# A change to a kernel

A Trainium2 kernel in raw Bass. Each change is traced through the code before it is run; then its result is given, and at the end why.

## The inputs

From the reference program:

~~~python
D_MODEL = 1024
BATCH = 1
SEQ = 256
DEPTH = 2
GRID_W = 64
MEM_LEN = 256
HEAD_DIM = 64
Q_BLOCK = 128
ROPE_THETA = 10000.0
LN_EPS = 1e-5
RMS_EPS = 1e-6
NA_HEADS = 4
NA_ROWS = 8
NA_COLS = 16
GQA_HEADS = 8
GQA_KV_HEADS = 2
GQA_GROUP = GQA_HEADS // GQA_KV_HEADS
MLA_HEADS = 4
MLA_Q_RANK = 256
MLA_KV_RANK = 128
MLA_NOPE = 64
MLA_ROPE = 32
MLA_V = 64
N_BRANCH = 3
A_WIDTH = NA_HEADS * HEAD_DIM
B_WIDTH = GQA_HEADS * HEAD_DIM
C_WIDTH = MLA_HEADS * MLA_V
IN_SPLITS = (A_WIDTH, A_WIDTH, A_WIDTH,
             B_WIDTH, GQA_KV_HEADS * HEAD_DIM, GQA_KV_HEADS * HEAD_DIM,
             MLA_Q_RANK, MLA_KV_RANK, MLA_ROPE,
             N_BRANCH * D_MODEL)
IN_COLS = sum(IN_SPLITS)
MEM_HEADS = 4
MEM_HEAD_DIM = D_MODEL // MEM_HEADS
D_FF = ((8 * D_MODEL // 3 + 127) // 128) * 128
N_EXPERTS = 8
TOP_K = 2
N_DENSE = (DEPTH + 1) // 2
N_MOE = DEPTH // 2
ALPHA = (2 * DEPTH) ** 0.25
BETA = (8 * DEPTH) ** -0.25
ROT_DIM = HEAD_DIM // 4
ROPE_THETA_2 = 500000.0
def setup_inputs(seed=0):
    out = dict(first_inputs(seed))
    for name, value in second_inputs(seed + 1).items():
        if name != "x":
            out[name + "_2"] = value
    return out
def setup_inputs(seed=0):
    import zlib
    import numpy as np
    out = dict(_drawn_inputs(seed))
    spreads = {}
    factors = {'na_rpb': 2.678,
     'gqa_q_norm': 7.368,
     'gqa_k_norm': 7.962,
     'mla_q_norm': 4.23,
     'mla_kv_norm': 3.431,
     'qk_norm_g_2': 3.703,
     'diff_subln_g_2': 4.268}
    for name, (base, spread) in spreads.items():
        noise = np.random.default_rng([zlib.crc32(name.encode()), seed]).standard_normal(out[name].shape)
        drawn = base * np.exp(spread * noise) if base else spread * noise
        out[name] = jnp.asarray(drawn.astype(out[name].dtype))
    for name, factor in factors.items():
        out[name] = (out[name] * factor).astype(out[name].dtype)
    return out
~~~

## The kernel

This version passes the check below. Parts that the changes do not touch are left out, as marked.

~~~python
from contextlib import ExitStack
import numpy as np
import concourse.bass as bass
from concourse import mybir
F32, F32R, BF16 = mybir.dt.float32, mybir.dt.float32r, mybir.dt.bfloat16
I32, U32 = mybir.dt.int32, mybir.dt.uint32
ALU, ACT, AX = mybir.AluOpType, mybir.ActivationFunctionType, mybir.AxisListType
P = 128
SEQ, D = 256, 1024
NT = SEQ // P
KT = D // P
CH = 512
DEPTH = 2
ALPHA = (2 * DEPTH) ** 0.25
NEG = -1.0e30
GONE = -3.0e38
GRID_W, NA_ROWS, NA_COLS = 64, 8, 16
ROWS = SEQ // GRID_W
NA_HEADS, GQA_HEADS, GQA_KV, MLA_HEADS, MEM_HEADS, HD = 4, 8, 2, 4, 4, 64
NOPE, ROPE_C, VC = 64, 32, 64
QR, KVR = 256, 128
DFF = 2816
HCH = CH // 2
NFF = DFF // HCH
EXPERTS = 8
GATES = 3 * D
AQ, AK, AV = 0, 256, 512
BQ, BK, BV = 768, 1280, 1408
# ... lines 29 to 31 left out
IDX_HEADS, TOPK = 8, 64
ROT2 = 16
class Chain:
    def __init__(self, eng, sem, seen):
        self.eng, self.sem, self.n, self.seen = eng, sem, 0, seen
    def wait(self, *tokens):
        for t in tokens:
            if t is None:
                continue
            sem, value = t
            if isinstance(value, int) and value <= self.seen.get(id(sem), 0):
                continue
            if isinstance(value, int):
                self.seen[id(sem)] = value
            self.eng.wait_ge(sem, value)
    def last(self):
        return (self.sem, self.n) if self.n else None
    def run(self, fn, *args, after=(), **kw):
        self.wait(*after, self.last())
        fn(*args, **kw).then_inc(self.sem, 1)
        self.n += 1
        return self.last()
    def mark(self, ins):
        ins.then_inc(self.sem, 1)
        self.n += 1
        return self.last()
def program(nc, A, C, out, stop=None):
    ctx = ExitStack()
    with ctx:
        def sb(name, shape, dt=F32):
            return ctx.enter_context(nc.sbuf_tensor(name, shape, dt))
        def sem(name):
            return ctx.enter_context(nc.semaphore(name))
        rawg = sb("raw_gu", [P, KT, CH])
        rawd = sb("raw_down", [P, 2, D])
        wh = sb("w_hi", [P, 2, KT, CH], F32R)
        wl = sb("w_lo", [P, 2, KT, CH], F32R)
        dh = sb("down_hi", [P, 2, D], F32R)
        dl = sb("down_lo", [P, 2, D], F32R)
        xh = sb("xT_hi", [P, KT, SEQ], F32R)
        xl = sb("xT_lo", [P, KT, SEQ], F32R)
        hh = sb("hiddenT_hi", [P, 2, SEQ], F32R)
        hl = sb("hiddenT_lo", [P, 2, SEQ], F32R)
        H = sb("residual", [P, NT, D])
        U = sb("token_scratch", [P, NT, D])
        Z = sb("projected", [P, NT, MAIN2])
        G = sb("gates", [P, NT, GATES])
        S = sb("scratch", [P, 5120])
        pb = sb("row_params", [P, 768])
        ident = sb("ident", [P, P])
        cmask = sb("causal", [P, NT, SEQ])
        ropeb = sb("rope_b", [P, NT, 2, HD])
        ropec = sb("rope_c", [P, NT, 2, ROPE_C])
# ... lines 85 to 87 left out
        st = sb("stats", [P, NT, 2, 6])
        mv = sb("mean_var", [P, NT, 2])
        ss = sb("sums", [P, 64])
        rs = sb("rstd", [P, 64])
        zb = sb("zeros", [P, CH], BF16)
        lam = sb("lambda", [P, 8])
        rh, rl = sb("router_hi", [P, KT, EXPERTS], F32R), sb("router_lo", [P, KT, EXPERTS], F32R)
        gt = pb[:, 256:256 + NT * EXPERTS * NFF].rearrange("p (t n) -> p t n", t=NT)
        rw = pb[:, 448:448 + KT * EXPERTS].rearrange("p (k e) -> p k e", e=EXPERTS)
        lg = sb("router_stats", [P, 8, 8])
        iota = sb("expert_numbers", [P, EXPERTS])
        pos = sb("positions", [P, NT], I32)
        invf = sb("inverse_frequencies", [P, ROT2 // 2])
        QKT = S[:, 0:2048].rearrange("p (b k n) -> p b k n", b=2, k=2)
        SM = S[:, 2048:3072].rearrange("p (b t n) -> p b t n", b=2, t=2)
        PR = S[:, 3072:4096].rearrange("p (b t n) -> p b t n", b=2, t=2)
        PT = S[:, 4096:5120].rearrange("p (b k n) -> p b k n", b=2, k=2)
        SG = S[:, 2048:2560].rearrange("p (t n) -> p t n", t=2)
        HB = S[:, 2560:3072].rearrange("p (t n) -> p t n", t=2)
        GR, BR = S[:, 0:D], S[:, D:2 * D]
        nab = rawd[:, :, :].rearrange("p t (h n) -> p t h n", n=SEQ)
        ISC = rawd[:, 0, 0:NT * SEQ].rearrange("p (t n) -> p t n", t=NT)
        SEL = rawd[:, 1, 0:NT * SEQ].rearrange("p (t n) -> p t n", t=NT)
        bank = [ctx.enter_context(nc.psum_tensor(f"bank{i}", [P, CH], F32)) for i in range(8)]
        def halves(b):
            return bank[b][:, :].rearrange("p (a n) -> p a n", a=2)
        s_ld, s_ldd = sem("w_loaded"), sem("down_loaded")
        s_hi, s_lo, s_hid, s_lod = sem("w_hi_cut"), sem("w_lo_cut"), sem("down_hi_cut"), sem("down_lo_cut")
        s_mm, s_ev = sem("product_done"), sem("product_read")
        s_si, s_tr, s_hth, s_htl, s_dn = sem("silu"), sem("hidden_turned"), sem("hiddenT_hi_cut"), sem(
            "hiddenT_lo_cut"), sem("down_done")
        s_out = sem("stored")
        s_snap = sem("snap")
        small = [sem(f"small{i}") for i in range(8)]
        SP = Chain(nc.sync, sem("sp"), {})
        PE = Chain(nc.tensor, sem("pe"), {})
        DV = Chain(nc.vector, sem("dve"), {})
        AC = Chain(nc.scalar, sem("act"), {})
        PO = Chain(nc.gpsimd, sem("pool"), {})
        V, T, K, Q, Y = nc.vector, nc.tensor, nc.scalar, nc.gpsimd, nc.sync
# ... lines 128 to 131 left out
        c.step = 0
        c.loads = 0
# ... lines 134 to 138 left out
        c.smallv = [0] * 8
        def at_least(chain, s, value):
            if isinstance(value, int):
                if value > 0:
                    chain.wait((s, value))
            else:
                chain.eng.wait_ge(s, value)
        def small_loads(pairs, after=()):
            k = c.small % 8
            PO.wait(*after, (small[k], c.smallv[k]) if c.smallv[k] else None)
            for dst, src in pairs:
                Q.dma_start(dst, src, allow_slow_non_contiguous=True).then_inc(small[k], 16)
            c.smallv[k] += 16 * len(pairs)
            c.small += 1
            return (small[k], c.smallv[k])
        def load_step(srcs, n=None):
            s = c.loads if n is None else n
            at_least(SP, s_lo, 2 * s)
            for dst, src in srcs:
                Y.dma_start(dst, src).then_inc(s_ld, 16)
            if n is None:
                c.more[s] = c.more.get(s - 1, c.more_last) + len(srcs) - 2
                c.more_last = c.more[s]
                c.loads += 1
        def linear_loads(w, c0, width):
            v = w.rearrange("(k p) n -> p k n", p=P)
            load_step([(rawg[:, 4 * u:4 * u + 4, 0:width], v[:, 4 * u:4 * u + 4, c0:c0 + width])
                       for u in range(2)])
        def cut(s, par, width=CH, at=None):
            more = 16 * c.more.get(s if at is None else at, c.more_last)
            for u in range(2):
                src = rawg[:, 4 * u:4 * u + 4, 0:width]
                hi = wh[:, par, 4 * u:4 * u + 4, 0:width]
                at_least(AC, s_ld, 32 * (s + 1) + more)
                at_least(AC, s_mm, 2 * (s - 1))
                K.copy(hi, src).then_inc(s_hi, 1)
                at_least(DV, s_hi, 2 * s + u + 1)
                V.tensor_tensor(wl[:, par, 4 * u:4 * u + 4, 0:width], src, hi.bitcast(F32),
                                ALU.subtract).then_inc(s_lo, 1)
        def three(acc, xk, wk, t, start, stop):
            (ah, al), (bh, bl) = xk, wk
            tok = slice(t * P, (t + 1) * P)
            T.matmul(acc, ah[:, tok], bh, start=start, stop=False)
            T.matmul(acc, ah[:, tok], bl, start=False, stop=False)
            return T.matmul(acc, al[:, tok], bh, start=False, stop=stop)
        def multiply(s, par, width=CH, groups=None):
# ... lines 185 to 195 left out
        def linear(n, evac, widths=None, next_width=CH, groups=None, last=False):
            base = c.step
            PE.wait(products_read())
            def one(i, j):
                s = base + i
                par = (base + j) % 2
                w_next = CH
                if isinstance(i, int):
                    w_next = widths[i + 1] if widths and i + 1 < n else (next_width if i + 1 == n else CH)
                if not (last and isinstance(i, int) and i == n - 1):
                    cut(s + 1, 1 - par, w_next, at=base + j + 1)
                multiply(s, par, widths[i] if widths and isinstance(i, int) else CH, groups)
                for t in range(NT):
                    evac(i, t, (s_mm, 2 * s + t + 1))
            pairs = (n - 2) // 2 if n >= 6 else 0
            if pairs:
                with nc.Fori(0, pairs) as r:
                    for j in range(2):
                        one(r * 2 + j, j)
                forget()
            for i in range(2 * pairs, n):
                one(i, i)
            c.step += n
        def products_read():
            return (s_ev, 2 * c.step)
        def forget():
            for e in engines:
                e.seen.clear()
        def turn(src, gain=None, after=()):
            done = {}
            PE.wait(*after)
            for r in range(KT // 2):
                b = 6 + r % 2
                for kk in range(2):
                    k = 2 * r + kk
                    for t in range(NT):
                        PE.wait(done.get(r - 2))
                        i = T.transpose(bank[b][:, kk * SEQ + t * P:kk * SEQ + (t + 1) * P],
                                        src[:, t, k * P:(k + 1) * P], ident[:, :])
                turned = PE.mark(i)
                if gain is None:
                    hi = AC.run(K.copy, xh[:, 2 * r:2 * r + 2, :], halves(b), after=[turned])
                    done[r] = DV.run(V.tensor_tensor, xl[:, 2 * r:2 * r + 2, :], halves(b),
                                     xh[:, 2 * r:2 * r + 2, :].bitcast(F32), ALU.subtract, after=[hi])
                else:
                    for k in (2 * r, 2 * r + 1):
                        hi = AC.run(K.activation, xh[:, k, :], halves(b)[:, k - 2 * r, :], ACT.Copy,
                                    scale=gain[:, k:k + 1], after=[turned])
                    for k in (2 * r, 2 * r + 1):
                        done[r] = DV.run(V.scalar_tensor_tensor, xl[:, k, :], halves(b)[:, k - 2 * r, :],
                                         gain[:, k:k + 1], xh[:, k, :].bitcast(F32), ALU.mult,
                                         ALU.subtract, after=[hi])
            return done[KT // 2 - 1]
        def ffn_loads(s, wa, wg, cc):
            load_step([(rawg[:, :, m * HCH:(m + 1) * HCH],
                        w.rearrange("(k p) n -> p k n", p=P)[:, :, bass.ds(cc * HCH, HCH)])
                       for m, w in enumerate((wa, wg))], n=s)
        def ffn_all_loads(wa, wg):
            if len(wa.shape) == 2:
                with nc.sync.Fori(0, NFF) as i:
                    ffn_loads(i + c.loads, wa, wg, i)
                c.loads += NFF
            else:
                with nc.sync.Fori(0, EXPERTS) as e:
                    with nc.sync.Fori(0, NFF) as i:
                        ffn_loads(e * NFF + i + c.loads, wa[e], wg[e], i)
                c.loads += EXPERTS * NFF
            SP.seen.clear()
        def ffn(n, wd, gate=None, after=(), last=False):
            s0, g0 = c.step, c.ff
            def load_down(i):
                at_least(AC, s_lod, g0 + i)
                K.dma_start(rawd[:, :, :], wd[bass.ds(i * HCH, HCH), :].rearrange("(k p) n -> p k n", p=P)
                            ).then_inc(s_ldd, 16)
# ... lines 270 to 286 left out
            def slot(i, j, first=False, cut_next=True, more=True):
                s, g, par = s0 + i, g0 + i, (s0 + j) % 2
                if cut_next:
                    cut(s + 1, 1 - par, CH, at=s0 + j + 1)
                multiply(s, par)
                if not first:
                    down(g - 1)
                for t in range(NT):
                    at_least(AC, s_mm, 2 * s + t + 1)
                    at_least(AC, s_ev, 2 * s - 1 + t)
                    K.activation(SG[:, t, :], bank[4 + t][:, 0:HCH], ACT.Silu).then_inc(s_si, 1)
                    at_least(DV, s_si, 2 * g + t + 1)
                    at_least(DV, s_tr, g)
                    V.scalar_tensor_tensor(HB[:, t, :], SG[:, t, :], gate(i, t) if gate else 1.0,
                                           bank[4 + t][:, HCH:CH], ALU.mult, ALU.mult).then_inc(s_ev, 1)
                for t in range(NT):
                    at_least(PE, s_ev, 2 * s + t + 1)
                    at_least(PE, s_htl, g)
                    for k in range(2):
                        tr = T.transpose(bank[6][:, k * SEQ + t * P:k * SEQ + (t + 1) * P],
                                         HB[:, t, k * P:(k + 1) * P], ident[:, :])
                tr.then_inc(s_tr, 1)
                at_least(AC, s_ldd, 16 * (g + 1))
                at_least(AC, s_dn, g)
                K.copy(dh[:, :, :], rawd[:, :, :]).then_inc(s_hid, 1)
                at_least(DV, s_hid, g + 1)
                V.tensor_tensor(dl[:, :, :], rawd[:, :, :], dh[:, :, :].bitcast(F32), ALU.subtract).then_inc(s_lod, 1)
                at_least(AC, s_tr, g + 1)
                K.copy(hh[:, :, :], halves(6)).then_inc(s_hth, 1)
                at_least(DV, s_hth, g + 1)
                V.tensor_tensor(hl[:, :, :], halves(6), hh[:, :, :].bitcast(F32), ALU.subtract).then_inc(s_htl, 1)
                if more:
                    load_down(i + 1)
# ... lines 320 to 332 left out
        def rsqrt(dst, src, after=()):
            return PO.run(Q.tensor_tensor, dst, src, mhalf[:, 0:src.shape[1]], ALU.pow, after=after)
        def layer_norm(g, b, after=()):
            rows = small_loads([(GR, g.partition_broadcast(P)), (BR, b.partition_broadcast(P))], after=after)
            DV.wait(*after)
            for t in range(NT):
                for m in range(2):
                    DV.run(V.bn_stats, st[:, t, m, :], U[:, t, m * CH:(m + 1) * CH])
                DV.run(V.bn_aggr, mv[:, t, :], st[:, t, :, :].rearrange("p a b -> p (a b)"))
                e = DV.run(V.tensor_scalar, ss[:, t:t + 1], mv[:, t, 1:2], 1e-5, None, ALU.add)
                r = rsqrt(rs[:, t:t + 1], ss[:, t:t + 1], after=[e])
                DV.run(V.tensor_scalar, H[:, t, :], U[:, t, :], mv[:, t, 0:1], rs[:, t:t + 1],
                       ALU.subtract, ALU.mult, after=[r])
                DV.run(V.tensor_tensor, H[:, t, :], H[:, t, :], GR, ALU.mult, after=[rows])
                DV.run(V.tensor_tensor, H[:, t, :], H[:, t, :], BR, ALU.add)
            return DV.last()
        def rms_rows(x, y, width, eps, col, after=()):
# ... lines 350 to 381 left out
        def heads3(x, c0, heads, d=HD):
            return x[:, c0:c0 + heads * d].rearrange("p (h d) -> p h d", d=d)
# ... lines 384 to 466 left out
        def head(q, k, v, out_, scale, dk=HD, dv=HD, nk=1, bias=None, weight=None):
            return dict(q=q, k=k, v=v, out=out_, scale=scale, dk=dk, dv=dv, nk=nk, bias=bias, weight=weight)
        def zc(c0, w=HD):
            return lambda t, k=0: Z[:, t, c0 + k * w:c0 + (k + 1) * w]
        def uc(c0, w=HD):
            return lambda t: U[:, t, c0:c0 + w]
        def to_tokens(dst, widths=None):
            def evac(i, t, done):
                w = widths[i] if widths and isinstance(i, int) else CH
                at_least(DV, *done)
                V.tensor_copy(dst[:, t, bass.ds(i * CH, w)], bank[4 + t][:, 0:w]).then_inc(s_ev, 1)
            return evac
        def to_gates(i, t, done):
            at_least(AC, *done)
            K.activation(G[:, t, bass.ds(i * CH, CH)], bank[4 + t][:, :], ACT.Sigmoid).then_inc(s_ev, 1)
        def add_residual(i, t, done):
            at_least(DV, *done)
            V.scalar_tensor_tensor(U[:, t, i * CH:(i + 1) * CH], H[:, t, i * CH:(i + 1) * CH], ALPHA,
                                   bank[4 + t][:, :], ALU.mult, ALU.add).then_inc(s_ev, 1)
        def add_to_h(i, t, done):
            at_least(DV, *done)
            V.tensor_tensor(H[:, t, i * CH:(i + 1) * CH], H[:, t, i * CH:(i + 1) * CH], bank[4 + t][:, :],
                            ALU.add).then_inc(s_ev, 1)
        def merge(i, t, done):
            at_least(DV, *done)
            cs = slice(i * CH, (i + 1) * CH)
            tmp = S[:, 0:CH]
            DV.run(V.tensor_tensor, U[:, t, cs], bank[3 * t][:, :], G[:, t, cs], ALU.mult)
            for b in (1, 2):
                DV.run(V.tensor_tensor, tmp, bank[3 * t + b][:, :], G[:, t, b * D + i * CH:b * D + (i + 1) * CH],
                       ALU.mult)
                if b == 1:
                    DV.run(V.tensor_tensor, U[:, t, cs], U[:, t, cs], tmp, ALU.add)
            DV.wait(DV.last())
            V.tensor_tensor(U[:, t, cs], U[:, t, cs], tmp, ALU.add).then_inc(s_ev, 1)
        def all_idle():
            return [e.last() for e in (PE, AC, DV, PO)] + [products_read()]
        def snapshot(name, l, src):
            if stop is None or f"{name}{l}" not in stop:
                return
            AC.wait(*all_idle())
            AC.eng.dma_start(stop[f"{name}{l}"].rearrange("a (t p) n -> p (a t) n", p=P), src[:, :, :]).then_inc(s_snap, 16)
            c.snap += 16
            for e in (AC, DV, PE):
                e.wait((s_snap, c.snap))
        def store_and_end(src):
            SP.wait(*all_idle())
            o = out.rearrange("a (t p) n -> p (a t) n", p=P)
            Y.dma_start(o, src).then_inc(s_out, 16)
            Y.wait_ge(s_out, 16)
        def route(m):
            w = small_loads([(rw[:, :, :], A["moe_router"][m].rearrange("(k p) e -> p k e", p=P))])
            hi = DV.run(V.tensor_copy, rh[:, :, :], rw[:, :, :], after=[w])
            DV.run(V.tensor_tensor, rl[:, :, :], rw[:, :, :], rh[:, :, :].bitcast(F32), ALU.subtract)
            PE.wait(DV.last())
            for t in range(NT):
                for k in range(KT):
                    i = three(bank[7][:, t * 8:(t + 1) * 8], (xh[:, k, :], xl[:, k, :]), (rh[:, k, :], rl[:, k, :]), t,
                              k == 0, k == KT - 1)
            scored = PE.mark(i)
            for t in range(NT):
                L, top, idx, num, e, g, g2 = (lg[:, j, :] for j in range(7))
                DV.run(V.tensor_copy, L, bank[7][:, t * 8:(t + 1) * 8], after=[scored])
                DV.run(V.max, top, L)
                DV.run(V.max_index, idx.bitcast(U32), top, L)
                DV.run(V.tensor_copy, num, idx.bitcast(U32))
                d = DV.run(V.tensor_tensor, e[:, 0:1], top[:, 1:2], top[:, 0:1], ALU.subtract)
                x = AC.run(K.activation, e[:, 1:2], e[:, 0:1], ACT.Exp, after=[d])
                DV.run(V.tensor_scalar, e[:, 2:3], e[:, 1:2], 1.0, None, ALU.add, after=[x])
                DV.run(V.reciprocal, e[:, 3:4], e[:, 2:3])
                DV.run(V.tensor_tensor, e[:, 4:5], e[:, 1:2], e[:, 3:4], ALU.mult)
                DV.run(V.tensor_scalar, g, iota[:, :], num[:, 0:1], e[:, 3:4], ALU.is_equal, ALU.mult)
                DV.run(V.tensor_scalar, g2, iota[:, :], num[:, 1:2], e[:, 4:5], ALU.is_equal, ALU.mult)
                DV.run(V.tensor_tensor, g, g, g2, ALU.add)
                DV.run(V.tensor_copy, gt[:, t, :].rearrange("p (e c) -> p e c", c=NFF),
                       g.unsqueeze(2).to_broadcast([P, EXPERTS, NFF]))
        def angles():
            load = small_loads([(pos[:, :], A["positions_2"].rearrange("a (t p) -> p (a t)", p=P)),
                                (invf[:, :], C["inv_freq"])], after=[DV.last()])
            n = NT * ROT2 // 2
            x, k, y, z = (S[:, 3072 + j * n:3072 + (j + 1) * n] for j in range(4))
            pf = lam[:, 0:NT]
            two_pi = 2 * np.pi
            c1 = 6.28125
            c2 = float(np.round((two_pi - c1) * 2 ** 20) / 2 ** 20)
            c3 = float(two_pi - c1 - c2)
            magic = 1.5 * 2.0 ** 23
            DV.run(V.tensor_copy, pf, pos[:, :], after=[load])
            for t in range(NT):
                DV.run(V.tensor_scalar, x[:, t * 8:(t + 1) * 8], invf[:, :], pf[:, t:t + 1], None, ALU.mult)
            DV.run(V.tensor_scalar, k, x, 1.0 / two_pi, magic, ALU.mult, ALU.add)
            DV.run(V.tensor_scalar, k, k, -magic, None, ALU.add)
            for part in (c1, c2, c3):
                DV.run(V.scalar_tensor_tensor, x, k, -part, x, ALU.mult, ALU.add)
            DV.run(V.tensor_scalar, y, x, float(np.pi / 2), None, ALU.add)
            DV.run(V.tensor_scalar, z, y, float(np.pi), None, ALU.is_gt)
            DV.run(V.scalar_tensor_tensor, y, z, -two_pi, y, ALU.mult, ALU.add)
            lim = 3.1415925
            for v in (x, y):
                DV.run(V.tensor_scalar, v, v, lim, -lim, ALU.min, ALU.max)
            AC.run(K.activation, k, x, ACT.Sin, after=[DV.last()])
            sc_ = AC.run(K.activation, z, y, ACT.Sin)
            for t in range(NT):
                sn, cs = k[:, t * 8:(t + 1) * 8], z[:, t * 8:(t + 1) * 8]
                DV.run(V.tensor_copy, rope2[:, t, 0, 0:8], cs, after=[sc_])
                DV.run(V.tensor_copy, rope2[:, t, 0, 8:16], cs)
                DV.run(V.tensor_scalar, rope2[:, t, 1, 0:8], sn, -1.0, None, ALU.mult)
                DV.run(V.tensor_copy, rope2[:, t, 1, 8:16], sn)
        def half_ffn_loads(l, j):
            ffn_all_loads(A["ffn_w_gate_2"][l, j], A["ffn_w_up_2"][l, j])
        def half_ffn(l, j, last=False):
            idle = all_idle()
            for t in range(NT):
                rms_rows(H[:, t, :], U[:, t, :], D, 1e-6, t, after=idle)
            PE.wait(turn(U, gain=cols[:, (3 * l + 2 * j) * KT:(3 * l + 2 * j + 1) * KT], after=all_idle()))
            done = ffn(NFF, A["ffn_w_down_2"][l, j], after=all_idle(), last=last)
            for t in range(NT):
                for m in range(2):
                    cs = slice(m * CH, (m + 1) * CH)
                    DV.run(V.scalar_tensor_tensor, H[:, t, cs], bank[2 * t + m][:, :], 0.5, H[:, t, cs],
                           ALU.mult, ALU.add, after=[done])
# ... lines 588 to 634 left out
        ROW_LN, ROW_Q, ROW_KV = 0, 48, 52
# ... lines 636 to 655 left out
        for l in range(DEPTH):
# ... lines 657 to 674 left out
            WUQ = S[:, 2816:3584].rearrange("p (k n) -> p k n", k=2)
            WUKV = S[:, 3584:4096]
# ... lines 677 to 703 left out
            for t in range(NT):
                rms_rows(Z[:, t, CDQ:CDQ + QR], Z[:, t, CDQ:CDQ + QR], QR, 1e-6, t)
                rms_rows(Z[:, t, CDKV:CDKV + KVR], Z[:, t, CDKV:CDKV + KVR], KVR, 1e-6, t)
            PE.wait(DV.last())
            CQT = S[:, 2048:2560].rearrange("p (k n) -> p k n", k=2)
            CKT = S[:, 2560:2816]
# ... lines 710 to 717 left out
            DV.run(V.tensor_scalar, CKT, halves(7)[:, 0, :], cols[:, ROW_KV + l:ROW_KV + l + 1], None, ALU.mult)
            PE.wait(DV.last(), latw)
            QC, KVC, KF = MAIN1, MAIN1 + 384, MAIN1 + 384 + 512
            for t in range(NT):
# ... lines 722 to 735 left out
                       bias=nab[:, :, h, :]) for h in range(NA_HEADS)]
            hs += [head(zc(BQ + h * HD), zc(BK + h // 4 * HD), zc(BV + h // 4 * HD), uc(256 + h * HD), HD ** -0.5)
                   for h in range(GQA_HEADS)]
            hs += [head(zc(QC + h * 96, 96), zc(KF + h * 96, 96), zc(KVC + h * 128 + NOPE), uc(768 + h * VC),
                        (NOPE + ROPE_C) ** -0.5, dk=96) for h in range(MLA_HEADS)]
            attention(hs, after=all_idle())
            wgu = A["ffn_w_gu"] if l % 2 == 0 else A["moe_w_gu"]
            ffn_all_loads(*(wgu[l // 2][..., m * DFF:(m + 1) * DFF] for m in range(2)))
            snapshot("heads", l, U)
            PE.wait(turn(U, after=all_idle()))
            linear(2, merge, groups=BRANCHES1)
            PE.wait(turn(U, after=all_idle()))
            linear(2, add_residual)
            layer_norm(A["ln_g"][l, 0], A["ln_b"][l, 0], after=all_idle())
            snapshot("mix", l, H)
            mem = small_loads([(U[:, :, :], A["mem"].rearrange("a (t p) n -> p (a t) n", p=P))], after=all_idle())
            PE.wait(turn(U, after=[mem] + all_idle()))
            linear(4, to_tokens(Z))
            PE.wait(turn(H, after=all_idle()))
            linear(2, to_tokens(G))
            w = D // MEM_HEADS
            def mem_head(h):
                return head(lambda t, k: G[:, t, h * w + k * P:h * w + (k + 1) * P],
                            lambda t, k: Z[:, t, h * w + k * P:h * w + (k + 1) * P],
                            lambda t: Z[:, t, D + h * w:D + (h + 1) * w], uc(h * w, w), w ** -0.5, dk=P, dv=w, nk=2)
            attention([mem_head(h) for h in range(MEM_HEADS)], after=all_idle())
            PE.wait(turn(U, after=all_idle()))
            linear(2, add_residual)
            layer_norm(A["ln_g"][l, 1], A["ln_b"][l, 1], after=all_idle())
            snapshot("mem", l, H)
            idle = all_idle()
            PE.wait(turn(H, after=idle))
            if l % 2 == 0:
                done = ffn(NFF, A["ffn_w_down"][l // 2], after=all_idle())
            else:
                route(l // 2)
                done = ffn(EXPERTS * NFF, A["moe_w_down"][l // 2].rearrange("e f n -> (e f) n"), gate=lambda i, t: gt[:, t, bass.ds(i, 1)], after=all_idle())
            for t in range(NT):
                for m in range(2):
                    cs = slice(m * CH, (m + 1) * CH)
                    DV.run(V.scalar_tensor_tensor, U[:, t, cs], H[:, t, cs], ALPHA, bank[2 * t + m][:, :],
                           ALU.mult, ALU.add, after=[done])
            layer_norm(A["ln_g"][l, 2], A["ln_b"][l, 2], after=all_idle())
            snapshot("ffn", l, H)
        angles()
        for l in range(DEPTH):
            last = l == DEPTH - 1
            half_ffn_loads(l, 0)
            half_ffn(l, 0)
            snapshot("ffn2", l, H)
            idle = all_idle()
            rowp = small_loads([(pb[:, 0:6 * HD], A["qk_norm_g_2"][l].rearrange("a b -> (a b)").partition_broadcast(P)),
                                (pb[:, 384:512], A["diff_subln_g_2"][l].partition_broadcast(P)),
                                (pb[:, 512:768], A["lambda_params_2"][l].rearrange("a b -> (a b)").partition_broadcast(P))],
# ... lines 790 to 794 left out
            for t in range(NT):
                rms_rows(H[:, t, :], U[:, t, :], D, 1e-6, t, after=idle)
            PE.wait(turn(U, gain=cols[:, (3 * l + 1) * KT:(3 * l + 2) * KT], after=all_idle()))
            linear(7, to_tokens(Z, W2), widths=W2)
            AC.eng.preload_act_table(ACT.Sigmoid)
            linear(6, to_gates)
            DV.wait(products_read(), rowp)
            def gain(j):
                return pb[:, j * HD:(j + 1) * HD]
# ... lines 804 to 841 left out
            snapshot("heads2", l, U)
            PE.wait(turn(U, after=all_idle()))
            linear(2, merge, groups=BRANCHES2)
            PE.wait(turn(U, after=all_idle()))
            linear(2, add_to_h)
            snapshot("mix2", l, H)
            half_ffn(l, 1, last=last)
        store_and_end(H[:, :, :])
INPUTS = ["x", "mem", "emb_ln_g", "emb_ln_b", "w_in", "na_rpb", "gqa_q_norm", "gqa_k_norm", "mla_q_norm",
# ... lines 851 to 854 left out
def shape_constants():
# ... lines 856 to 858 left out
    def axial(dim):
        n = dim // 4
        inv = (f(10000.0) ** (-np.arange(n, dtype=f) / f(n))).astype(f)
        ang = np.concatenate([row[:, None] * inv, col[:, None] * inv], axis=1)
        c, s = np.cos(ang).astype(f), np.sin(ang).astype(f)
        tab = np.stack([np.concatenate([c, c], 1), np.concatenate([-s, s], 1)], axis=1)
        return np.ascontiguousarray(tab.reshape(NT, P, 2, dim).transpose(1, 0, 2, 3))
    causal = np.where(t[None, :] <= t[:, None], 0.0, NEG).astype(f).reshape(NT, P, SEQ).transpose(1, 0, 2)
    c = np.arange(GRID_W)
    first = np.clip(c - NA_COLS // 2, 0, GRID_W - NA_COLS)[:, None]
    window = np.where((c[None, :] >= first) & (c[None, :] < first + NA_COLS), 0.0, NEG).astype(f)
    inv2 = (500000.0 ** (-np.arange(0, ROT2, 2) / ROT2)).astype(f)
    return {"ident": np.eye(P, dtype=f), "causal": np.ascontiguousarray(causal), "rope_b": axial(HD),
            "rope_c": axial(ROPE_C), "flip": np.kron(np.eye(P // GRID_W, dtype=f), np.eye(GRID_W, dtype=f)[::-1]),
            "window": np.tile(window, (P // GRID_W, ROWS)),
            "inv_freq": np.tile(inv2, (P, 1)), "iota": np.tile(np.arange(EXPERTS, dtype=f), (P, 1))}
def kernel(**inputs):
    import concourse.bacc as bacc
    from concourse.bass_utils import run_bass_kernel_spmd
    nc = bacc.Bacc("TRN2", target_bir_lowering=False, num_devices=1, dynamic_dma_scratch_size=4096)
    arrays = {}
    def given(name, a):
        a = np.ascontiguousarray(a)
        arrays[name] = a
        return nc.dram_tensor(name, a.shape, mybir.dt.from_np(a.dtype), kind="ExternalInput").ap()
    A = {name: given(f"in_{name}", inputs[name]) for name in INPUTS}
    C = {name: given(f"const_{name}", a) for name, a in shape_constants().items()}
    out = nc.dram_tensor("out", (1, SEQ, D), F32, kind="ExternalOutput").ap()
    program(nc, A, C, out)
    return run_bass_kernel_spmd(nc, [arrays], core_ids=[0]).results[0]["out"]
~~~

## The check

Each version is built for the chip and then run in the instruction-level simulator with its race detector on. The run must end, and the outputs must be finite and agree with the reference within bounds. A version can fail by a data race, a semaphore race, a deadlock, NaN or inf, wrong values, a read of memory that it has not written, or a refusal by the build. The simulator fills memory that was never written with NaN and refuses most reads of bytes that still belong to an earlier tile.

## Change 1, to the kernel above

~~~diff
--- before.py
+++ after.py
@@ -74,7 +74,9 @@
         hl = sb("hiddenT_lo", [P, 2, SEQ], F32R)
         H = sb("residual", [P, NT, D])
         U = sb("token_scratch", [P, NT, D])
+        z_offset = nc.sbuf_base
         Z = sb("projected", [P, NT, MAIN2])
+        g_offset = nc.sbuf_base
         G = sb("gates", [P, NT, GATES])
         S = sb("scratch", [P, 5120])
         pb = sb("row_params", [P, 768])
@@ -92,7 +94,7 @@
         zb = sb("zeros", [P, CH], BF16)
         lam = sb("lambda", [P, 8])
         rh, rl = sb("router_hi", [P, KT, EXPERTS], F32R), sb("router_lo", [P, KT, EXPERTS], F32R)
-        gt = pb[:, 256:256 + NT * EXPERTS * NFF].rearrange("p (t n) -> p t n", t=NT)
+        flag = sb("again", [P, 1], I32)
         rw = pb[:, 448:448 + KT * EXPERTS].rearrange("p (k e) -> p k e", e=EXPERTS)
         lg = sb("router_stats", [P, 8, 8])
         iota = sb("expert_numbers", [P, EXPERTS])
@@ -118,6 +120,7 @@
             "hiddenT_lo_cut"), sem("down_done")
         s_out = sem("stored")
         s_snap = sem("snap")
+        s_again = sem("ranks_lowered")
         small = [sem(f"small{i}") for i in range(8)]
         SP = Chain(nc.sync, sem("sp"), {})
         PE = Chain(nc.tensor, sem("pe"), {})
@@ -514,9 +517,29 @@
             o = out.rearrange("a (t p) n -> p (a t) n", p=P)
             Y.dma_start(o, src).then_inc(s_out, 16)
             Y.wait_ge(s_out, 16)
+        at_z, at_g = z_offset, g_offset
+        def over(name, shape, offset):
+            return nc.alloc_sbuf_tensor_at(name, shape, F32R, offset=offset)
+        HH = over("tokens_hi", [P, NT, D], at_z)
+        HL = over("tokens_lo", [P, NT, D], at_z + 4 * NT * D)
+        SEL_R = over("gather", [P, 2, NT, P], at_z + 8 * NT * D)
+        SEL_T = over("scatter", [P, 2, SEQ], at_z + 8 * NT * D + 2048)
+        YH = over("expert_out_hi", [P, D], at_g)
+        YL = over("expert_out_lo", [P, D], at_g + 4 * D)
+        Gf = G[:, :, :].rearrange("p t n -> p (t n)")
+        rawg2 = Gf[:, 2 * D:2 * D + KT * CH].rearrange("p (k n) -> p k n", n=CH)
+        rawd2 = S[:, 3072:5120].rearrange("p (k n) -> p k n", n=D)
+        RAWG, RAWD = (rawg, rawg2), (rawd, rawd2)
+        before, ones, slot_no = S[:, 0:P], S[:, P:2 * P], S[:, 2 * P:3 * P]
+        rank = S[:, 384:400].rearrange("p (t e) -> p t e", t=NT)
+        chose = S[:, 400:416].rearrange("p (t e) -> p t e", t=NT)
+        g8 = S[:, 416:432].rearrange("p (t e) -> p t e", t=NT)
+        gslot = S[:, 432:434]
+        total, many = S[:, 440:448], S[:, 450:451]
         def route(m):
-            w = small_loads([(rw[:, :, :], A["moe_router"][m].rearrange("(k p) e -> p k e", p=P))])
-            hi = DV.run(V.tensor_copy, rh[:, :, :], rw[:, :, :], after=[w])
+            w = small_loads([(rw[:, :, :], A["moe_router"][m].rearrange("(k p) e -> p k e", p=P)),
+                             (before, C["before"]), (ones, C["ones"]), (slot_no, C["slots"])], after=all_idle())
+            DV.run(V.tensor_copy, rh[:, :, :], rw[:, :, :], after=[w])
             DV.run(V.tensor_tensor, rl[:, :, :], rw[:, :, :], rh[:, :, :].bitcast(F32), ALU.subtract)
             PE.wait(DV.last())
             for t in range(NT):
@@ -524,8 +547,9 @@
                     i = three(bank[7][:, t * 8:(t + 1) * 8], (xh[:, k, :], xl[:, k, :]), (rh[:, k, :], rl[:, k, :]), t,
                               k == 0, k == KT - 1)
             scored = PE.mark(i)
-            for t in range(NT):
-                L, top, idx, num, e, g, g2 = (lg[:, j, :] for j in range(7))
+            L, top, idx, num, e, g2 = (lg[:, j, :] for j in range(6))
+            for t in range(NT):
+                g = g8[:, t, :]
                 DV.run(V.tensor_copy, L, bank[7][:, t * 8:(t + 1) * 8], after=[scored])
                 DV.run(V.max, top, L)
                 DV.run(V.max_index, idx.bitcast(U32), top, L)
@@ -538,8 +562,241 @@
                 DV.run(V.tensor_scalar, g, iota[:, :], num[:, 0:1], e[:, 3:4], ALU.is_equal, ALU.mult)
                 DV.run(V.tensor_scalar, g2, iota[:, :], num[:, 1:2], e[:, 4:5], ALU.is_equal, ALU.mult)
                 DV.run(V.tensor_tensor, g, g, g2, ALU.add)
-                DV.run(V.tensor_copy, gt[:, t, :].rearrange("p (e c) -> p e c", c=NFF),
-                       g.unsqueeze(2).to_broadcast([P, EXPERTS, NFF]))
+                DV.run(V.tensor_scalar, chose[:, t, :], iota[:, :], num[:, 0:1], None, ALU.is_equal)
+                DV.run(V.tensor_scalar, g2, iota[:, :], num[:, 1:2], None, ALU.is_equal)
+                DV.run(V.tensor_tensor, chose[:, t, :], chose[:, t, :], g2, ALU.add)
+            PE.wait(DV.last())
+            T.matmul(bank[7][:, 0:8], before, chose[:, 0, :], start=True, stop=True)
+            T.matmul(bank[7][:, 8:16], ones, chose[:, 0, :], start=True, stop=False)
+            T.matmul(bank[7][:, 8:16], before, chose[:, 1, :], start=False, stop=True)
+            T.matmul(bank[7][:, 16:24], ones, chose[:, 0, :], start=True, stop=False)
+            i = T.matmul(bank[7][:, 16:24], ones, chose[:, 1, :], start=False, stop=True)
+            ranked = PE.mark(i)
+            DV.run(V.tensor_copy, S[:, 384:400], bank[7][:, 0:16], after=[ranked])
+            DV.run(V.tensor_copy, total, bank[7][:, 16:24])
+            DV.run(V.tensor_reduce, many, total, AX.X, ALU.max)
+            DV.run(V.tensor_scalar, many, many, P + 0.5, None, ALU.is_gt)
+            DV.run(V.tensor_copy, flag[:, :], many)
+            for t in range(NT):
+                DV.run(V.tensor_scalar, U[:, t, :], H[:, t, :], ALPHA, None, ALU.mult)
+            for t in range(NT):
+                hi = AC.run(K.copy, HH[:, t, :], H[:, t, :], after=[DV.last()])
+                DV.run(V.tensor_tensor, HL[:, t, :], H[:, t, :], HH[:, t, :].bitcast(F32), ALU.subtract, after=[hi])
+        names = ["ld0", "ld1", "ldd0", "ldd1", "hi", "lo", "hid", "lod", "mm", "ev", "si", "tr", "hth", "htl", "dn", "sel", "ga", "xhi",
+                 "xlo", "tp", "st", "gs", "yh", "yl", "sc", "ua"]
+        passes = [{x: sem(f"moe{q}_{x}") for x in names} for q in range(2)]
+        def at(eng, s, value):
+            if not isinstance(value, int) or value > 0:
+                eng.wait_ge(s, value)
+        def moe_loads(q, wgu):
+            def load(e, j, f, fp):
+                n = e * NFF + f
+                par = (j + fp) % 2
+                at(Y, q["lo"], 2 * n - 2)
+                for m in range(2):
+                    Y.dma_start(RAWG[par][:, :, m * HCH:(m + 1) * HCH],
+                                wgu[e].rearrange("(k p) n -> p k n", p=P)[:, :, bass.ds(f * HCH + m * DFF, HCH)]
+                                ).then_inc(q[f"ld{par}"], 16)
+            def expert(e, j):
+                load(e, j, 0, 0)
+                if isinstance(e, int) and e == 0:
+                    load(e, j, 1, 1)
+                    load(e, j, 2, 2)
+                with nc.sync.Fori(1 if isinstance(e, int) and e == 0 else 0, NFF // 2) as r:
+                    for fp in (1, 2):
+                        load(e, j, r * 2 + fp, fp)
+            expert(0, 0)
+            expert(1, 1)
+            with nc.sync.Fori(1, EXPERTS // 2) as r:
+                for j in range(2):
+                    expert(r * 2 + j, j)
+            SP.seen.clear()
+        def moe_pass(q, wd):
+            s = q
+            def load_down(n, par):
+                at(K, s["lod"], n - 1)
+                K.dma_start(RAWD[par][:, :, :], wd[bass.ds(n * HCH, HCH), :].rearrange("(k p) n -> p k n", p=P)
+                            ).then_inc(s[f"ldd{par}"], 16)
+            def cut_up(n, par):
+                for u in range(2):
+                    src, hi, lo = (x[:, 4 * u:4 * u + 4, :] for x in (RAWG[par], wh[:, par, :, :], wl[:, par, :, :]))
+                    at(K, s[f"ld{par}"], 16 * (n - par) + 32)
+                    at(K, s["mm"], n - 1)
+                    K.copy(hi, src).then_inc(s["hi"], 1)
+                    at(V, s["hi"], 2 * n + u + 1)
+                    V.tensor_tensor(lo, src, hi.bitcast(F32), ALU.subtract).then_inc(s["lo"], 1)
+            def down_products(n, par, j):
+                at(T, s["lod"], n + 1)
+                at(T, s["htl"], n + 1)
+                tok = slice(par * P, (par + 1) * P)
+                for k in range(2):
+                    for xx, ww in ((hh, dh), (hh, dl), (hl, dh)):
+                        for m in range(2):
+                            mm = T.matmul(bank[2 * j + m][:, :], xx[:, k, tok], ww[:, k, m * CH:(m + 1) * CH],
+                                          start=False, stop=False, skip_group_check=True)
+                mm.then_inc(s["dn"], 1)
+            def slot(e, j, f, fp, prev, cut_next=True):
+                n = e * NFF + f
+                par = (j + fp) % 2
+                if cut_next:
+                    cut_up(n + 1, 1 - par)
+                if fp == 0:
+                    at(T, s["xlo"], 2 * e + 2)
+                at(T, s["ev"], n - 1)
+                for k in range(KT):
+                    if k % 4 == 0:
+                        at(T, s["lo"], 2 * n + k // 4 + 1)
+                    mm = three(bank[4 + par][:, :], (xh[:, k, :], xl[:, k, :]), (wh[:, par, k, :], wl[:, par, k, :]), j,
+                               k == 0, k == KT - 1)
+                mm.then_inc(s["mm"], 1)
+                if prev is not None:
+                    down_products(n - 1, 1 - par, prev)
+                at(K, s["mm"], n + 1)
+                at(K, s["ev"], n - 1)
+                K.activation(SG[:, par, :], bank[4 + par][:, 0:HCH], ACT.Silu).then_inc(s["si"], 1)
+                at(V, s["si"], n + 1)
+                at(V, s["tr"], n - 1)
+                if fp == 0:
+                    at(V, s["gs"], e + 1)
+                V.scalar_tensor_tensor(HB[:, par, :], SG[:, par, :], gslot[:, j:j + 1], bank[4 + par][:, HCH:CH],
+                                       ALU.mult, ALU.mult).then_inc(s["ev"], 1)
+                at(T, s["ev"], n + 1)
+                at(T, s["htl"], n)
+                for k in range(2):
+                    tr = T.transpose(bank[6][:, k * P:(k + 1) * P], HB[:, par, k * P:(k + 1) * P], ident[:, :])
+                tr.then_inc(s["tr"], 1)
+                at(K, s[f"ldd{par}"], 8 * (n - par) + 16)
+                at(K, s["dn"], n)
+                K.copy(dh[:, :, :], RAWD[par][:, :, :]).then_inc(s["hid"], 1)
+                at(V, s["hid"], n + 1)
+                V.tensor_tensor(dl[:, :, :], RAWD[par][:, :, :], dh[:, :, :].bitcast(F32), ALU.subtract
+                                ).then_inc(s["lod"], 1)
+                tok = slice(par * P, (par + 1) * P)
+                src = bank[6][:, 0:2 * P].rearrange("p (k n) -> p k n", k=2)
+                at(K, s["tr"], n + 1)
+                K.copy(hh[:, :, tok], src).then_inc(s["hth"], 1)
+                at(V, s["hth"], n + 1)
+                V.tensor_tensor(hl[:, :, tok], src, hh[:, :, tok].bitcast(F32), ALU.subtract).then_inc(s["htl"], 1)
+                if cut_next:
+                    load_down(n + 1, 1 - par)
+            def gather(e, j):
+                at(V, s["tp"], e - 1)
+                for t in range(NT):
+                    i = V.tensor_scalar(SEL_R[:, j, t, :], slot_no, rank[:, t, bass.ds(e, 1)], chose[:, t, bass.ds(e, 1)],
+                                        ALU.is_equal, ALU.mult)
+                i.then_inc(s["sel"], 1)
+                at(T, s["sel"], e + 1)
+                at(T, s["gs"], e)
+                for h in range(2):
+                    at(T, s["xlo"], 2 * e + h)
+                    for kk in range(4):
+                        ks = slice((4 * h + kk) * P, (4 * h + kk + 1) * P)
+                        for t in range(NT):
+                            for x in (HH, HL):
+                                i = T.matmul(bank[7][:, kk * P:(kk + 1) * P], x[:, t, ks], SEL_R[:, j, t, :],
+                                             start=t == 0 and x is HH, stop=t == 1 and x is HL)
+                    i.then_inc(s["ga"], 1)
+                    src = bank[7][:, :].rearrange("p (k n) -> p k n", n=P)
+                    xs = (slice(None), slice(4 * h, 4 * h + 4), slice(j * P, (j + 1) * P))
+                    at(K, s["ga"], 2 * e + h + 1)
+                    K.copy(xh[xs], src).then_inc(s["xhi"], 1)
+                    at(V, s["xhi"], 2 * e + h + 1)
+                    V.tensor_tensor(xl[xs], src, xh[xs].bitcast(F32), ALU.subtract).then_inc(s["xlo"], 1)
+                at(T, s["xlo"], 2 * e + 2)
+                for t in range(NT):
+                    T.transpose(bank[7][:, t * P:(t + 1) * P], SEL_R[:, j, t, :].bitcast(F32), ident[:, :])
+                for t in range(NT):
+                    i = T.matmul(bank[7][:, SEQ:SEQ + 1], SEL_R[:, j, t, :].bitcast(F32), g8[:, t, bass.ds(e, 1)],
+                                 start=t == 0, stop=t == 1)
+                i.then_inc(s["tp"], 1)
+                at(K, s["tp"], e + 1)
+                at(K, s["sc"], 2 * e - 2)
+                K.copy(SEL_T[:, j, :], bank[7][:, 0:SEQ]).then_inc(s["st"], 1)
+                at(V, s["st"], e + 1)
+                V.tensor_copy(gslot[:, j:j + 1], bank[7][:, SEQ:SEQ + 1]).then_inc(s["gs"], 1)
+            def open_sums(e, j):
+                at(T, s["ua"], 2 * e - 2)
+                for m in range(2):
+                    T.matmul(bank[2 * j + m][:, :], zb[:, 0:P], zb[:, :], start=True, stop=False,
+                             skip_group_check=True)
+            def scatter(e, j):
+                for m in range(2):
+                    cs = slice(m * CH, (m + 1) * CH)
+                    at(K, s["dn"], e * NFF + NFF)
+                    at(K, s["sc"], 2 * e)
+                    K.copy(YH[:, cs], bank[2 * j + m][:, :]).then_inc(s["yh"], 1)
+                    at(V, s["yh"], 2 * e + m + 1)
+                    V.tensor_tensor(YL[:, cs], bank[2 * j + m][:, :], YH[:, cs].bitcast(F32), ALU.subtract
+                                    ).then_inc(s["yl"], 1)
+                at(T, s["yl"], 2 * e + 2)
+                at(T, s["st"], e + 1)
+                for t in range(NT):
+                    at(T, s["ua"], 2 * e + t)
+                    for m in range(2):
+                        cs = slice(m * CH, (m + 1) * CH)
+                        T.matmul(bank[2 * j + m][:, :], SEL_T[:, j, t * P:(t + 1) * P], YH[:, cs], start=True, stop=False)
+                        i = T.matmul(bank[2 * j + m][:, :], SEL_T[:, j, t * P:(t + 1) * P], YL[:, cs], start=False, stop=True)
+                    i.then_inc(s["sc"], 1)
+                    at(V, s["sc"], 2 * e + t + 1)
+                    at(V, s["ua"], 2 * e + t)
+                    for m in range(2):
+                        cs = slice(m * CH, (m + 1) * CH)
+                        i = V.tensor_tensor(U[:, t, cs], U[:, t, cs], bank[2 * j + m][:, :], ALU.add)
+                    i.then_inc(s["ua"], 1)
+            def expert(e, j, first=False, last=False):
+                slot(e, j, 0, 0, None if first else 1 - j)
+                open_sums(e, j)
+                if not first:
+                    scatter(e - 1, 1 - j)
+                if not last:
+                    gather(e + 1, 1 - j)
+                a, b = (1 if first else 0), NFF // 2 - (1 if last else 0)
+                if first:
+                    slot(e, j, 1, 1, j)
+                    slot(e, j, 2, 2, j)
+                with nc.Fori(a, b) as r:
+                    for fp in (1, 2):
+                        slot(e, j, r * 2 + fp, fp, j)
+                if last:
+                    slot(e, j, NFF - 2, 1, j)
+                    slot(e, j, NFF - 1, 2, j, cut_next=False)
+            K.preload_act_table(ACT.Silu)
+            load_down(0, 0)
+            cut_up(0, 0)
+            gather(0, 0)
+            expert(0, 0, first=True)
+            expert(1, 1)
+            with nc.Fori(1, EXPERTS // 2 - 1) as r:
+                for j in range(2):
+                    expert(r * 2 + j, j)
+            expert(EXPERTS - 2, 0)
+            expert(EXPERTS - 1, 1, last=True)
+            down_products(EXPERTS * NFF - 1, (EXPERTS * NFF - 1) % 2, 1)
+            scatter(EXPERTS - 1, 1)
+        def moe(m, g_free):
+            wgu = A["moe_w_gu"][m]
+            wd = A["moe_w_down"][m].rearrange("e f n -> (e f) n")
+            everything = [(s, v) for q in passes for s, v in ((q["ua"], 2 * EXPERTS), (q["dn"], EXPERTS * NFF))]
+            SP.wait((s_lo, 2 * c.loads), *g_free)
+            moe_loads(passes[0], wgu)
+            for e in (PE, DV, AC):
+                e.wait(*all_idle())
+            moe_pass(passes[0], wd)
+            for e in (PE, DV, AC, SP, PO):
+                for x, v in everything[:2]:
+                    e.eng.wait_ge(x, v)
+                e.wait(*all_idle())
+            again = nc.values_load(flag[0:1, 0:1], min_val=0, max_val=1)
+            with nc.If(again > 0):
+                V.tensor_scalar(S[:, 384:400], S[:, 384:400], -float(P), None, ALU.add).then_inc(s_again, 1)
+                for e in (V, T, K, Y, Q):
+                    e.wait_ge(s_again, 1)
+                moe_loads(passes[1], wgu)
+                moe_pass(passes[1], wd)
+                for e in (PE, DV, AC, SP, PO):
+                    for x, v in everything[2:]:
+                        e.eng.wait_ge(x, v)
+            forget()
         def angles():
             load = small_loads([(pos[:, :], A["positions_2"].rearrange("a (t p) -> p (a t)", p=P)),
                                 (invf[:, :], C["inv_freq"])], after=[DV.last()])
@@ -739,8 +996,8 @@
             hs += [head(zc(QC + h * 96, 96), zc(KF + h * 96, 96), zc(KVC + h * 128 + NOPE), uc(768 + h * VC),
                         (NOPE + ROPE_C) ** -0.5, dk=96) for h in range(MLA_HEADS)]
             attention(hs, after=all_idle())
-            wgu = A["ffn_w_gu"] if l % 2 == 0 else A["moe_w_gu"]
-            ffn_all_loads(*(wgu[l // 2][..., m * DFF:(m + 1) * DFF] for m in range(2)))
+            if l % 2 == 0:
+                ffn_all_loads(*(A["ffn_w_gu"][l // 2][:, m * DFF:(m + 1) * DFF] for m in range(2)))
             snapshot("heads", l, U)
             PE.wait(turn(U, after=all_idle()))
             linear(2, merge, groups=BRANCHES1)
@@ -759,28 +1016,32 @@
                             lambda t, k: Z[:, t, h * w + k * P:h * w + (k + 1) * P],
                             lambda t: Z[:, t, D + h * w:D + (h + 1) * w], uc(h * w, w), w ** -0.5, dk=P, dv=w, nk=2)
             attention([mem_head(h) for h in range(MEM_HEADS)], after=all_idle())
+            g_free = all_idle()
             PE.wait(turn(U, after=all_idle()))
-            linear(2, add_residual)
+            linear(2, add_residual, last=l % 2 == 1)
             layer_norm(A["ln_g"][l, 1], A["ln_b"][l, 1], after=all_idle())
             snapshot("mem", l, H)
             idle = all_idle()
             PE.wait(turn(H, after=idle))
             if l % 2 == 0:
                 done = ffn(NFF, A["ffn_w_down"][l // 2], after=all_idle())
+                for t in range(NT):
+                    for m in range(2):
+                        cs = slice(m * CH, (m + 1) * CH)
+                        DV.run(V.scalar_tensor_tensor, U[:, t, cs], H[:, t, cs], ALPHA, bank[2 * t + m][:, :],
+                               ALU.mult, ALU.add, after=[done])
             else:
                 route(l // 2)
-                done = ffn(EXPERTS * NFF, A["moe_w_down"][l // 2].rearrange("e f n -> (e f) n"), gate=lambda i, t: gt[:, t, bass.ds(i, 1)], after=all_idle())
-            for t in range(NT):
-                for m in range(2):
-                    cs = slice(m * CH, (m + 1) * CH)
-                    DV.run(V.scalar_tensor_tensor, U[:, t, cs], H[:, t, cs], ALPHA, bank[2 * t + m][:, :],
-                           ALU.mult, ALU.add, after=[done])
+                moe(l // 2, g_free)
+                half_ffn_loads(0, 0)
+                cut(c.step, c.step % 2)
             layer_norm(A["ln_g"][l, 2], A["ln_b"][l, 2], after=all_idle())
             snapshot("ffn", l, H)
         angles()
         for l in range(DEPTH):
             last = l == DEPTH - 1
-            half_ffn_loads(l, 0)
+            if l > 0:
+                half_ffn_loads(l, 0)
             half_ffn(l, 0)
             snapshot("ffn2", l, H)
             idle = all_idle()
@@ -871,7 +1132,8 @@
     return {"ident": np.eye(P, dtype=f), "causal": np.ascontiguousarray(causal), "rope_b": axial(HD),
             "rope_c": axial(ROPE_C), "flip": np.kron(np.eye(P // GRID_W, dtype=f), np.eye(GRID_W, dtype=f)[::-1]),
             "window": np.tile(window, (P // GRID_W, ROWS)),
-            "inv_freq": np.tile(inv2, (P, 1)), "iota": np.tile(np.arange(EXPERTS, dtype=f), (P, 1))}
+            "inv_freq": np.tile(inv2, (P, 1)), "before": np.triu(np.ones((P, P), f), 1), "ones": np.ones((P, P), f),
+            "slots": np.tile(np.arange(P, dtype=f), (P, 1)), "iota": np.tile(np.arange(EXPERTS, dtype=f), (P, 1))}
 def kernel(**inputs):
     import concourse.bacc as bacc
     from concourse.bass_utils import run_bass_kernel_spmd
~~~

### Trace

1. Hunks in order.
 - `z_offset`, `g_offset` record the SBUF base before `Z` and `G`. `gt` goes and `flag` [P,1] I32 comes. `s_again` is added.
 - F32R tensors HH, HL, SEL_R and SEL_T are laid over Z; YH and YL over G. `rawg2` is a G view, `rawd2` an S view, and small views sit in S[0:451].
 - `route` loads three constants, writes g8, chose, rank and flag, uses bank 7, and fills U, HH and HL.
 - `passes` adds 52 semaphores. `moe_loads`, `moe_pass` and `moe` use banks 0-7.
 - The main loop drops the MoE `ffn_all_loads`, adds `g_free` and `last=`, then `half_ffn_loads(0, 0)` and `cut(c.step, ...)`. Three constants are added.

2. Do the overlays fit? HH and HL take 8192 bytes each, SEL_R 2·2·128·4 = 2048, SEL_T 2048: 20480 bytes, or 2560 columns of Z per t. MAIN2's definition is left out, but `QC, KVC, KF = MAIN1, MAIN1 + 384, MAIN1 + 384 + 512` and the heads put Z beyond 896+384 columns past MAIN1, and BV+128 = 1536 is below MAIN1. That exceeds 2560. In G, YH and YL take 2048 floats and rawg2 takes 2048..6144, exactly 2·3072. rawd2 is S[3072:5120], 2048 floats. SG and HB hold 2048..3072, and the small views end at 451. No overlap inside the pass.

3. Are Z and G free? SP waits `(s_lo, 2 * c.loads), *g_free`, where g_free is taken after memory attention, G's last reader. The later `linear(2, add_residual)` uses H, U and banks. HH is written by AC `after=[DV.last()]`, and DV has already waited on PE through layer_norm's `after=all_idle()`. Closed.

4. Can SP's wait be met? `last=l % 2 == 1` stops the final linear from cutting a nonexistent step, so s_lo ends at two per load. The ordinary loads precede the removed `ffn_all_loads` in SP order, or the old cuts would have mismatched; some of those lines are left out. After the MoE, `cut(c.step, c.step % 2)` supplies the step that the old last slot cut. The 88 removed steps are even in number, and parity comes from c.step anyway. `at_least(AC, s_mm, 2 * (s - 1))` is already met, and AC has waited for the MoE's dn.

5. Routing. `np.triu(..., 1)` as lhsT gives output m the sum over k<m, an exclusive prefix. Columns 8:16 add all of tile 0, columns 16:24 form the total. Each `start=True` clears the bits of the bank but not its data, as the Trainium skill's PSUM page states, and each group is finished before the next begins. An expert receives at most 256 tokens, so two passes of 128 slots suffice. A count of 128 does not exceed 128.5; 129 does.

6. MoE load counts. NFF=11, n=11e+f, par=(e+f)%2.
 - n=0: both loads reach ld0=32; the wait is 16·0+32.
 - n=1: ld1=32; the wait is 32. n=2: ld0=64; the wait is 64. n=87: ld1=44·32=1408; the wait is 16·86+32=1408.
 - Overwrite of n by n+2 waits lo 2(n+2)-2=2n+2, both subtractions of n. V's lo follows K's hi.
 - Down: n=87 waits 8·86+16=704=44·16. Reuse waits lod n-1, the cut of n-2. Each parity has its own semaphore with one load step in flight, so early engine increments cannot pass a wait.

7. Slot ranges. Expert 0 does f=0,1,2, then r=1..4 gives 3..10. Middle experts do 0, then 1..10. Expert 7 does 0, 1..8, 9, 10. The load loops cover the same n. Dynamic e covers 2..5 in compute and 2..7 in loads, with 6 and 7 explicit in compute.

8. Slot handshakes, n=0, 12, 87. `cut_up(n+1)` waits mm≥n, so n-1's reads of that wh half are over. The bank 4+par write waits ev≥n-1, covering n-2; V's read follows K's by si. HB reuse waits tr≥n-1. Bank 6 waits htl≥n, and V's subtraction follows K's hth. dh waits dn≥n, supplied by `down_products(n - 1)` in the same T slot before the transposes. hh's half is overwritten after tr≥n+1, and PE finishes matmuls in program order, so down n-2 is complete. No cycle: for n=12, T needs lo 26 from slot 11 and lod/htl 12 from slot 11.

9. Gather. xh half 1-j for e+1 is overwritten after ga, which follows slot (e,0) in T and hence all of e-1. SEL_R waits tp≥e-1. Bank 7: h=1 waits xlo 2e+1, the next gather waits xlo and gs, and V's gs copy follows K's st, so K and V do not share the bank at once. SEL_T waits sc≥2e-2, scatter(e-2). PSUM operands are on V, K and T only. Scalars and matmul operands come from written chose, rank and g8; unused slots are products with zero, not unwritten bytes.

10. Sums. Expert e's slot 0 adds expert e-1's last product to bank pair 1-j, then `open_sums(e, j)` zeroes pair j after ua≥2e-2, and slot 1 adds to j. Scatter(e-1) waits dn≥11e, exactly the count then. YH reuse waits sc≥2e' for its own expert number e'; T overwrites the pair after yl 2e'+2. For t=1 T waits ua 2e'+1, after V read t=0. End: down 87 in half 1, dn=88, ua=16, matching `everything`.

11. Only the last of two V instructions increments sel or ua. Could the first be late? The Trainium skill's PSUM page calls VectorE's queue strict FIFO, and its VectorE page says consecutive operations drain in turn. That page warns about a same-engine read with no wait, but here the reader is T behind the second instruction's completion, and U's next V read waits ua. T's overwrite of the bank pair waits ua too. This looks sound, with a little doubt about how the detector treats it.

12. Second pass. All five engines wait ua and dn before `values_load`; flag was written before route's later DV operations. Inside the If, rank is lowered and every engine waits s_again, then a fresh semaphore set begins at zero. Pass-two ends are waited for inside. `forget()` clears cached waits made on either path. Ranks 128..255 become 0..127; the first ones become negative and match no slot.

13. Values: U starts at ALPHA·H, each expert's gated result is added, and layer_norm follows. HH+HL and YH+YL keep the split precision. SP's `half_ffn_loads(0, 0)` overwrites rawg after its own ua/dn wait; layer_norm's GR/BR load on PO waits likewise.

14. Weighing: no fault is found. The riskiest new access is the reuse of bank pair 2j for both accumulation and scatter; `at(T, s["ua"], 2 * e - 2)` and `at(T, s["yl"], 2 * e + 2)` close it. Residual risk lies in builder calls such as `alloc_sbuf_tensor_at`, `tensor_reduce` argument order, and the If with nested loops. The forecast is a pass.

Verdict before the run: it passes the check (chance of passing: 75 in 100).

### Result

The version passed the check.

## Why change 1 passed

A near version failed with a data race:

~~~text
RaceCondition: Single-core race (core 0)
READ(scratch) without proper synchronization with prior op WRITE(scratch) which is DVE instruction #831, but this READ is only synchronized with DVE instructions through #830.
Prior Instruction I-7452 : DVE TensorCopy wait:S[moe0_st]>=1 out=[dt.float32@scratch_set+432:[[5120, 128], [1, 1]]] in=[dt.float32@bank7_set+256:[[512, 128], [1, 1]]]  update:S[moe0_gs]++1
[cut]
~~~

From that version to this one:

~~~diff
--- before.py
+++ after.py
@@ -657,4 +657,6 @@
                 at(V, s["si"], n + 1)
                 at(V, s["tr"], n - 1)
+                if fp == 0:
+                    at(V, s["gs"], e + 1)
                 V.scalar_tensor_tensor(HB[:, par, :], SG[:, par, :], gslot[:, j:j + 1], bank[4 + par][:, HCH:CH],
                                        ALU.mult, ALU.mult).then_inc(s["ev"], 1)
@@ -745,8 +747,8 @@
                 slot(e, j, 0, 0, None if first else 1 - j)
                 open_sums(e, j)
+                if not first:
+                    scatter(e - 1, 1 - j)
                 if not last:
                     gather(e + 1, 1 - j)
-                if not first:
-                    scatter(e - 1, 1 - j)
                 a, b = (1 if first else 0), NFF // 2 - (1 if last else 0)
                 if first:
@@ -788,5 +790,6 @@
             with nc.If(again > 0):
                 V.tensor_scalar(S[:, 384:400], S[:, 384:400], -float(P), None, ALU.add).then_inc(s_again, 1)
-                V.wait_ge(s_again, 1)
+                for e in (V, T, K, Y, Q):
+                    e.wait_ge(s_again, 1)
                 moe_loads(passes[1], wgu)
                 moe_pass(passes[1], wd)
~~~

The place that the message points to is `gslot`. VectorE writes it at the end of `gather`, and VectorE later reads it as the per-partition scalar of `V.scalar_tensor_tensor(HB[:, par, :], ...)`. In this version `if fp == 0: at(V, s["gs"], e + 1)` stands before that read. For expert 0 it waits for `gs` to reach 1, which is what the named `TensorCopy` raises.

The near version lacks those two lines. Its message names DVE instruction #831, the copy from bank 7 column 256 to scratch+432, which is `gslot[:, 0:1]`, with `moe0_st>=1` (expert 0). The reader is not named; it is likely slot 0's multiply. "Only synchronized ... through #830" fits: slot 0's matmuls wait `xlo` 2, so `mm` and then `si` prove the second `xl` subtraction finished. That subtraction is the VectorE instruction issued just before the copy, so nothing on this path proves the copy.

The rule comes from the message: VectorE program order alone does not order a write and a later read on it. The Trainium skill's VectorE page agrees that the drain does not make such a read safe, but says one intervening operation removes the measured stale read. Here two `cut_up(1, ...)` subtractions intervene, so harm on the chip from this race is doubtful (not run). The second hunk of the diff mends a separate fault, which the message does not report: with `gather(e + 1, 1 - j)` before `scatter(e - 1, 1 - j)`, ScalarE's wait for `sc` 2e ahead of the `SEL_T` copy stands before the `YH` copies that this scatter needs to raise `sc`, so from e = 1 on the near version would deadlock.

The trace in hindsight. The forecast was right, but no step decided the risk that the near run exposes. Step 9 follows `gs` only as bank 7's guard, and step 8 lists the multiply's neighbours without its scalar `gslot` or the wait `at(V, s["gs"], e + 1)`. Step 11 recalls the same-engine warning yet applies it only to paired increments. Step 14 ranks the bank pairs first.

Recounted: 1408 and 704 for n=87, 26 for slot 12, 20480 bytes, `dn` 88 and `ua` 16 all hold.

Steps 2 and 4 rest partly on left-out lines. The pass settles, for the checker, step 11's doubt about the paired increments and step 14's about the builder calls. Whether the second pass ran is not shown.

To carry over. When a small per-partition scalar is written by VectorE and read later by VectorE, look for a wait on that write's own semaphore before the first read, and check which instruction the waits through other engines really prove finished.
